# A change to a kernel

A Trainium2 kernel in raw Bass. Each change is traced through the code before it is run; then its result is given, and at the end why.

## The inputs

From the reference program:

~~~python
D_MODEL = 2048
BATCH = 1
SEQ = 256
DEPTH = 2
N_A = DEPTH // 2
N_B = DEPTH - N_A
DA_HEADS = 8
DA_HEAD_DIM = 128
DA_ROT = DA_HEAD_DIM // 4
DA_QKV = 3 * DA_HEADS * 2 * DA_HEAD_DIM
MLA_HEADS = 16
Q_LORA = 384
KV_LORA = 512
QK_NOPE = 128
QK_ROPE = 64
V_DIM = 128
D_FF = 4 * D_MODEL
ROPE_THETA = 500000.0
Q_BLOCK = 128
NORM_EPS = 1e-6
SUBLN_EPS = 1e-5
kernel_name = "yoco_diffattn_mla_hybrid"
_drawn_inputs = setup_inputs
def setup_inputs(seed: int = 0) -> dict:
    key = jax.random.key(seed)
    ks = jax.random.split(key, 24)
    f32 = jnp.float32
    def w(k, shape, fan_in):
        return jax.random.normal(k, shape, f32) * (fan_in ** -0.5)
    def gain(k, shape):
        return 1.0 + 0.02 * jax.random.normal(k, shape, f32)
    return {
        "x": jax.random.normal(ks[0], (BATCH, SEQ, D_MODEL), f32),
        "positions": jnp.broadcast_to(jnp.arange(SEQ, dtype=jnp.int32), (BATCH, SEQ)),
        "a_norm_g": gain(ks[1], (N_A, D_MODEL)),
        "a_w_qkv": w(ks[2], (N_A, D_MODEL, DA_QKV), D_MODEL),
        "a_lambda": 0.1 * jax.random.normal(ks[3], (N_A, 4, DA_HEAD_DIM), f32),
        "a_subln_g": gain(ks[4], (N_A, 2 * DA_HEAD_DIM)),
        "a_w_o": w(ks[5], (N_A, DA_HEADS * 2 * DA_HEAD_DIM, D_MODEL), DA_HEADS * 2 * DA_HEAD_DIM),
        "kv_in_norm_g": gain(ks[6], (D_MODEL,)),
        "w_dkv": w(ks[7], (D_MODEL, KV_LORA + QK_ROPE), D_MODEL),
        "kv_norm_g": gain(ks[8], (KV_LORA,)),
        "w_ukv": w(ks[9], (KV_LORA, MLA_HEADS * (QK_NOPE + V_DIM)), KV_LORA),
        "b_norm_g": gain(ks[10], (N_B, D_MODEL)),
        "b_w_dq": w(ks[11], (N_B, D_MODEL, Q_LORA), D_MODEL),
        "b_q_norm_g": gain(ks[12], (N_B, Q_LORA)),
        "b_w_uq": w(ks[13], (N_B, Q_LORA, MLA_HEADS * (QK_NOPE + QK_ROPE)), Q_LORA),
        "b_w_o": w(ks[14], (N_B, MLA_HEADS * V_DIM, D_MODEL), MLA_HEADS * V_DIM),
        "mlp_norm_g": gain(ks[15], (DEPTH, D_MODEL)),
        "w_up": w(ks[16], (DEPTH, D_MODEL, D_FF), D_MODEL),
        "w_down": w(ks[17], (DEPTH, D_FF, D_MODEL), D_FF),
        "final_norm_g": gain(ks[18], (D_MODEL,)),
    }
def setup_inputs(seed=0):
    import zlib
    import numpy as np
    out = dict(_drawn_inputs(seed))
    spreads = {}
    factors = {'a_subln_g': 4.101,
     'kv_in_norm_g': 8.0,
     'kv_norm_g': 8.0,
     'b_norm_g': 8.0,
     'b_q_norm_g': 8.0,
     'mlp_norm_g': 2.714,
     'final_norm_g': 2.868}
    for name, (base, spread) in spreads.items():
        noise = np.random.default_rng([zlib.crc32(name.encode()), seed]).standard_normal(out[name].shape)
        drawn = base * np.exp(spread * noise) if base else spread * noise
        out[name] = __import__('jax').numpy.asarray(drawn.astype(out[name].dtype))
    for name, factor in factors.items():
        out[name] = (out[name] * factor).astype(out[name].dtype)
    return out
~~~

## The kernel

This version passes the check below. Parts that the changes do not touch are left out, as marked.

~~~python
from contextlib import ExitStack
import concourse.bass as bass
import numpy as np
from concourse import mybir
F32 = mybir.dt.float32
F32R = mybir.dt.float32r
I32 = mybir.dt.int32
ALU = mybir.AluOpType
ACT = mybir.ActivationFunctionType
AX = mybir.AxisListType
P = 128
SEQ, D = 256, 2048
TT = SEQ // P
KC = D // P
NB = 512
DFF = 4 * D
DA_HEADS, DA_DIM, DA_ROT = 8, 128, 32
MLA_HEADS, Q_LORA, KV_LORA, NOPE, ROPE, VDIM = 16, 384, 512, 128, 64, 128
THETA = 500000.0
EPS, SUB_EPS = 1e-6, 1e-5
# ... lines 21 to 25 left out
DA_PAIRS = DA_HEADS // 2
QUARTERS = DFF // D
JB = D // NB
MLA_PAIRS = MLA_HEADS // 2
B_QKV = 0
B_WO = B_QKV + 3 * DA_PAIRS
B_MLP = [B_WO + JB, 0]
# ... lines 33 to 36 left out
B_MLP[1] = B_BWO + JB
B_END = B_MLP[1] + 2 * JB * QUARTERS
U_UP, U_QUARTER = JB, JB + JB // 2
# ... lines 40 to 46 left out
V_INIT, V_WO, V_MLP0, V_BWO, V_MLP1 = 0, 4, 8, 12, 16
# ... lines 48 to 56 left out
def rope_frequencies():
    a = np.float32(THETA) ** (-np.arange(0, DA_ROT, 2, dtype=np.float32) / np.float32(DA_ROT))
    b = np.float32(THETA) ** (-np.arange(0, ROPE, 2, dtype=np.float32) / np.float32(ROPE))
    return np.tile(np.concatenate([a, b]).astype(np.float32)[None], (P, 1))
def trunk(nc, x, positions, a_norm_g, a_w_qkv, a_lambda, a_subln_g, a_w_o, kv_in_norm_g, w_dkv, kv_norm_g,
# ... lines 62 to 70 left out
    out_tok = out[0].rearrange("(t p) n -> p t n", p=P)
    with ExitStack() as ctx:
        def sb(name, shape, dt=F32):
            return ctx.enter_context(nc.sbuf_tensor(name, shape, dt))
        def psum(name, shape):
            return ctx.enter_context(nc.psum_tensor(name, shape, F32))
        def sem(name):
            return ctx.enter_context(nc.semaphore(name))
        xs = sb("xs", [P, TT, D])
        opA = sb("opA", [P, KC, 2, SEQ], F32R)
        opB = sb("opB", [P, KC, 2, SEQ], F32R)
        raw = sb("raw", [P, 4, 4, NB])
        whi = sb("whi", [P, 8, NB], F32R)
        wlo = sb("wlo", [P, 8, NB], F32R)
        stage = sb("stage", [P, TT, NB])
        kv_sb = sb("kv_sb", [P, 2, TT, NB])
# ... lines 87 to 96 left out
        junk = sb("junk", [P, 2, NB])
# ... lines 98 to 104 left out
        cosB, sinB = sb("cosB", [P, TT, ROPE]), sb("sinB", [P, TT, ROPE])
        lam_s = sb("lam_s", [P, 8])
        neg_half = sb("neg_half", [P, 4])
        xss = sb("xss", [P, 5, TT, JB])
# ... lines 109 to 114 stand in the diff
        nmax = sb("nmax", [P, 4, TT])
        bias = sb("bias", [P, 4, TT])
        rowsum = sb("rowsum", [P, 4, TT])
        rinv = sb("rinv", [P, 4, TT])
        rneg = sb("rneg", [P, 4, TT])
        oss = sb("oss", [P, 4])
        oms = sb("oms", [P, 4])
        ors = sb("ors", [P, 4])
# ... lines 123 to 128 stand in the diff
        gain_rows = up_sb[0:G_END, 0, 0, 0:P]
        sq = sq_sb[:].rearrange("p (h f t) -> p h f t", h=2, f=2)
        whi_up = whi[:].rearrange("p (s c) (a n) -> p s (c a) n", s=4, a=2)
        wlo_up = wlo[:].rearrange("p (s c) (a n) -> p s (c a) n", s=4, a=2)
# ... lines 133 to 140 left out
        acc = [psum(f"acc{s}", [P, 2, NB]) for s in range(2)]
        side = [psum(f"side{i}", [P, NB]) for i in range(4)]
        raw_ready = [sem(f"raw_ready{r}") for r in range(4)]
        first_ready = sem("first_ready")
        dq_ready = [sem(f"dq_ready{r}") for r in range(4)]
        x_in = [sem(f"x_in{j}") for j in range(JB)]
        small_in = sem("small_in")
# ... lines 148 to 153 stand in the diff
        gains_ready = sem("gains_ready")
        trig_step = sem("trig_step")
        tables_ready = sem("tables_ready")
        lam_step = sem("lam_step")
        hi_ready = sem("hi_ready")
# ... lines 159 to 170 stand in the diff
        qkT_done = sem("qkT_done")
        qkT_ready = sem("qkT_ready")
        scores_done = sem("scores_done")
        masked = sem("masked")
# ... lines 175 to 199 left out
        latT_done = sem("latT_done")
        latT_hi = sem("latT_hi")
        latT_lo = sem("latT_lo")
# ... lines 203 to 208 stand in the diff
        def _(sp):
            def quad(b, r, src, first=False):
                if not first:
                    sp.wait_ge(lo_ready, 8 * b + 2 * r - 6)
                sp.dma_start(raw[:, r, 0:src.shape[1], 0:src.shape[2]], src).then_inc(raw_ready[r], 16)
# ... lines 214 to 216 left out
            def whole_up(b, w, col):
                for r in range(4):
                    sp.wait_ge(lo_ready, 8 * b + 2 * r - 6)
                    sp.dma_start(raw[:, r].rearrange("p c (a n) -> p (c a) n", a=2),
                                 w[:, 8 * (r % 2):8 * (r % 2) + 8, bass.ds(col + SEQ * (r // 2), SEQ)]).then_inc(raw_ready[r], 16)
            def qkv(p, first):
                if first:
                    sp.dma_start(gain_rows_a, a_norm_g[0].rearrange("(c p) -> c p", p=P)).then_inc(gain_a_in, 16)
                    def small_loads():
                        sp.dma_start(pos_i[:], positions.rearrange("a (t p) -> p (a t)", p=P),
                                      allow_slow_non_contiguous=True).then_inc(small_in, 16)
                        sp.dma_start(invf[:], freqs).then_inc(small_in, 16)
                        sp.dma_start(lam_rows, a_lambda.rearrange("a r n -> (a r n)").partition_broadcast(P).rearrange(
                            "p (r n) -> p r n", r=4)).then_inc(small_in, 16)
                        for row, g in ((G_MLP[0], mlp_norm_g[0]), (G_MLP[1], mlp_norm_g[1]), (G_KVIN, kv_in_norm_g),
                                       (G_B, b_norm_g[0]), (G_KV, kv_norm_g), (G_Q, b_q_norm_g[0]), (G_SUB, a_subln_g[0])):
                            n = g.shape[0] // P
                            sp.dma_start(gain_rows[row - KC:row - KC + n, :], g.rearrange("(c p) -> c p", p=P)).then_inc(gains_in, 16)
                    for j in range(JB):
                        sp.dma_start(xs[:, :, NB * j:NB * j + NB], x_tok[:, :, NB * j:NB * j + NB]).then_inc(x_in[j], 16)
                        if j == JB - 1:
                            small_loads()
                        if j == 0:
                            sp.dma_start(raw[:, 0, 0:2, :], W_QKV[:, 0:2, 0:NB]).then_inc(first_ready, 16)
                            sp.dma_start(raw[:, 0, 2:4, :], W_QKV[:, 2:4, 0:NB]).then_inc(raw_ready[0], 16)
# ... lines 242 to 245 left out
                whole(B_QKV + 3 * p + 1, W_QKV, NB * p + D)
                whole(B_QKV + 3 * p + 2, W_QKV, NB * p + 2 * D)
            qkv(0, True)
            with sp.Fori(1, DA_PAIRS) as p:
                qkv(p, False)
            with sp.Fori(0, JB) as j:
                whole(B_WO + j, W_O, NB * j)
            def mlp(l):
                with sp.Fori(0, QUARTERS) as q:
                    with sp.Fori(0, JB) as j:
                        whole_up(B_MLP[l] + 2 * JB * q + j, W_UP[l], D * q + NB * j)
                    with sp.Fori(0, JB) as j:
                        whole(B_MLP[l] + 2 * JB * q + JB + j, W_DOWN[l], NB * j, row=KC * q)
            mlp(0)
            whole(B_DKV, W_DKV, 0)
            for r in range(4):
                quad(B_RQ, r, W_DKV[:, 4 * r:4 * r + 4, KV_LORA:KV_LORA + ROPE])
                sp.dma_start(raw[:, r, :, ROPE:ROPE + Q_LORA], W_DQ[:, 4 * r:4 * r + 4, :]).then_inc(dq_ready[r], 16)
            with sp.Fori(0, MLA_PAIRS // 2) as g:
                for u in range(2):
                    quad(B_MLA + g, 2 * u, W_UKV[:, :, bass.ds(2 * NB * g + NB * u, NB)])
                    quad(B_MLA + g, 2 * u + 1, W_UQ[:, :, bass.ds(2 * Q_LORA * g + Q_LORA * u, Q_LORA)])
# ... lines 268 to 278 stand in the diff
            nc.gpsimd.memset(ident[:], 0.0).then_inc(const_ready, 1)
            nc.gpsimd.memset(mask[:], 0.0).then_inc(const_ready, 1)
            pool.wait_ge(const_ready, 3)
            nc.gpsimd.affine_select(out=ident[:], in_=ident[:], compare_op=ALU.not_equal, fill=1.0, base=0,
# ... lines 283 to 288 left out
            def stream_scale(t):
                pool.wait_ge(xstat, 2 * t + 2)
                nc.gpsimd.tensor_tensor(rs[:, t, :], xms2[:, t, :], neg_half[:, 0:TT], ALU.pow).then_inc(rs_ready, 1)
            def sub_norm(p):
                pool.wait_ge(oms_ready, p + 1)
                nc.gpsimd.tensor_tensor(ors[:], oms[:], neg_half[:], ALU.pow).then_inc(ors_ready, 1)
            stream_scale(0)
            with pool.Fori(0, DA_PAIRS) as p:
                sub_norm(p)
            stream_scale(2)
# ... lines 299 to 305 stand in the diff
            def wait_bank(s, uses, bank):
                if not (isinstance(uses, int) and uses == 0):
                    pe.wait_ge(drained[s], 2 * uses - 1 + bank)
            def half_tok(b, hf, s, op, n=NB, chunks=2, first=False, last=False, uses=0, urgent=False):
                pe.wait_ge(lo_ready, 8 * b + hf + 1)
                place = 2 * (hf % 4)
                order = [(c, t) for c in range(chunks) for t in range(TT)]
                if urgent and (first or last):
                    order = [(c, t) for t in range(TT) for c in range(chunks)]
                for c, t in order:
                    if first and c == 0:
                        wait_bank(s, uses, t)
                    a_hi, a_lo = (op[c][i][:, P * t:P * t + P] for i in range(2))
                    w_hi, w_lo = whi[:, place + c, 0:n], wlo[:, place + c, 0:n]
                    o = acc[s][:, t, 0:n]
                    mm(o, a_hi, w_hi, start=first and c == 0, stop=False)
                    mm(o, a_hi, w_lo, start=False, stop=False)
                    done = mm(o, a_lo, w_hi, start=False, stop=last and c == chunks - 1)
                    if urgent and last and t == 0 and c == chunks - 1:
                        done.then_inc(bank0_done, 1)
                done.then_inc(pe_halves, 1)
            def chunks_of(buf, c0, n=2):
                return [[buf[:, c0 + c, i, :] for i in range(2)] for c in range(n)]
            def block_tok(b, s, uses, buf, n=NB, ready=None, aside=None, urgent=False):
                for hf in range(8):
                    if ready:
                        ready(hf)
                    half_tok(b, hf, s, chunks_of(buf, 2 * hf), n, first=hf == 0, last=hf == 7, uses=uses,
                             urgent=urgent)
                    if aside and hf in aside:
                        aside[hf]()
            def block_feat(b, uses, ready=None, aside=None):
                for h in range(2):
                    a = acc[1 - h]
                    for g in range(4):
# ... lines 341 to 344 left out
                        for c, f in tiles:
                            if g == 0 and c == 0:
                                wait_bank(1 - h, uses[1 - h], f)
                            mm(a[:, f, :], whi_up[:, g, c, P * f:P * f + P], opA[:, 4 * g + c, :, :],
                               start=g == 0 and c == 0, stop=False, skip_group_check=True)
                        pe.wait_ge(lo_ready, 8 * b + 4 * h + g + 1)
# ... lines 351 to 356 left out
            def transpose_x(v, s=None, uses=None):
                if s is not None:
                    pe.wait_ge(drained[s], 2 * uses)
# ... lines 360 to 409 left out
            def da_values(p, v_drained, banks_read=None):
# ... lines 411 to 413 left out
                for h in range(2):
                    pe.wait_ge(attnT_ready, 2 * p + h + 1)
                    cols = slice(2 * DA_DIM * h, 2 * DA_DIM * (h + 1))
# ... lines 417 to 428 left out
            def opA_ready(first):
                return lambda hf: pe.wait_ge(xT_lo, 4 * (first + hf // 2) + 4)
            def qkv(p, first):
                b = B_QKV + 3 * p
                prev = None if first else p - 1
                if first:
                    block_tok(b, 0, 0, opA, urgent=True, ready=opA_ready(V_INIT), aside={
                        0: lambda: transpose_x_in(1), 1: lambda: transpose_x_in(2), 3: lambda: transpose_x_in(3)})
                else:
                    block_tok(b, 0, 2 * p, opA, urgent=True)
                block_tok(b + 1, 1, p, opA, urgent=True, aside={0: transpose_gains, 5: lambda: transpose_qk(2 * p, 0)} if first else {
# ... lines 440 to 442 left out
                aside = {3: lambda: transpose_qk(2 * p + 1, 2), 5: lambda: da_scores(p, first)}
                if not first:
                    aside[1] = lambda: transpose_o(prev)
                block_tok(b + 2, 0, 2 * p + 1, opA, urgent=True, aside=aside)
# ... lines 447 to 450 left out
            block_tok(B_WO, 1, U_WO[1], opB, ready=lambda hf: pe.wait_ge(opB_lo, 2 * hf + 2), aside={
# ... lines 452 to 454 left out
            def out_proj(b0, uses, v0):
                for j in range(1, JB):
                    s, ps = (j + 1) % 2, j % 2
# ... lines 458 to 463 stand in the diff
                    return [u[s] + U_QUARTER * q + j for s in range(2)]
                def up(q):
                    with pe.Fori(0, JB) as j:
                        block_feat(B_MLP[l] + 2 * JB * q + j, up_uses(q, j))
                def hidden_ready(q):
                    return lambda hf: pe.wait_ge(hid_lo, 2 * JB * (QUARTERS * l + q) + hf + 1)
                for j in range(JB):
                    block_feat(B_MLP[l] + j, up_uses(0, j), ready=None if j else opA_ready(v_in), aside={} if j else {
                        0: lambda: transpose_x(v_in + JB - 1, 0, u[0])})
                with pe.Fori(0, QUARTERS - 1) as q:
                    with pe.Fori(0, JB // 2) as i:
                        for k in range(2):
                            block_tok(B_MLP[l] + 2 * JB * q + JB + 2 * i + k, 1 - k, u[1 - k] + U_QUARTER * q + U_UP + i, opB,
                                      ready=hidden_ready(q))
                    up(q + 1)
# ... lines 479 to 489 stand in the diff
                pe.wait_ge(xT_lo, 4 * (V_MLP0 + JB))
                for k in range(2):
                    for cc in range(2):
# ... lines 493 to 496 left out
            block_tok(B_DKV, 1, U_DKV[1], opA, ready=opA_ready(V_MLP0), aside={
                1: lambda: transpose_x(V_MLP0 + JB - 1, 0, U_DKV[0])})
            block_tok(B_RQ, 0, U_DKV[0], opA, n=ROPE + Q_LORA, aside={2: transpose_ckv})
            def transpose_cq():
                pe.wait_ge(drained[0], 2 * (U_DKV[0] + 1))
                for c in range(3):
                    for t in range(TT):
                        bank, col = (side[3], SEQ * c) if c < 2 else (side[2], SEQ)
                        tr(bank[:, col + P * t:col + P * t + P], kv_sb[:, 1, t, ROPE + P * c:ROPE + P * c + P], ident[:])
# ... lines 506 to 509 left out
            ckvT = chunks_of(opB, 12, 4)
            cqT = chunks_of(opA, 0, 3)
# ... lines 512 to 514 left out
            def half_kv(b, hf, op, first, uses):
                pe.wait_ge(lo_ready, 8 * b + hf + 1)
                place = 2 * (hf % 4)
                for c in range(2):
                    w_hi, w_lo = (w[:, place + c, :].rearrange("p (h a n) -> p h a n", h=2, a=2) for w in (whi, wlo))
                    c_hi, c_lo = op[c]
                    start, end = first and c == 0, not first and c == 1
                    if start:
                        wait_bank(1, uses, 0)
# ... lines 524 to 528 left out
                    if start:
                        wait_bank(1, uses, 1)
                    for t in range(TT):
                        o = acc[1][:, 1, SEQ * t:SEQ * t + SEQ].rearrange("p (h n) -> p h n", h=2)
                        a_hi, a_lo = (v[:, P * t:P * t + P] for v in (c_hi, c_lo))
# ... lines 534 to 609 left out
        def _(act):
            fn = nc.scalar.activation
            def split(b, hf, kind=None):
# ... lines 613 to 622 left out
                if kind in ("dkv", "rq"):
                    for c in range(2):
                        k = 4 * r + c0 + c
                        parts = [(0, NB, G_KVIN)] if kind == "dkv" else [(0, ROPE, G_KVIN), (ROPE, ROPE + Q_LORA, G_B)]
                        for n0, n1, g in parts:
                            done = fn(whi[:, place + c, n0:n1], raw[:, r, c0 + c, n0:n1], ACT.Copy,
                                      scale=gains[:, g + k:g + k + 1])
# ... lines 630 to 641 left out
            def used(b):
                act.wait_ge(pe_halves, 8 * b + 8)
            def x_squares(v, s, uses):
                j = v % JB
                for t in range(TT):
                    act.wait_ge(drained[s], 2 * uses + t - 1)
                    act.wait_ge(xsq, 2 * v + t - 1)
                    fn(junk[:, t, :], xs[:, t, NB * j:NB * j + NB], ACT.Square,
                       accum_out=xss[:, v // JB, t, j:j + 1]).then_inc(xsq, 1)
# ... lines 651 to 659 left out
            def start_tables():
# ... lines 661 to 663 left out
                for tab, k, f0, n, s0, s1 in tables:
                    fn(tab[:, :, 0:n], trig[:, k, :, f0:f0 + n], ACT.Sin, scale=s0)
                    fn(tab[:, :, n:2 * n], trig[:, k, :, f0:f0 + n], ACT.Sin, scale=s1).then_inc(tables_ready, 1)
                act.wait_ge(lam_step, 2)
                fn(lam_s[:, 2:4], lam_s[:, 0:2], ACT.Exp).then_inc(lam_step, 1)
            def start_squares(groups):
                for v in groups:
                    act.wait_ge(x_in[v], 16)
                    for t in range(TT):
                        if v:
                            act.wait_ge(xsq, 2 * v + t - 1)
                        fn(junk[:, t, :], xs[:, t, NB * v:NB * v + NB], ACT.Square,
                           accum_out=xss[:, 0, t, v:v + 1]).then_inc(xsq, 1)
# ... lines 677 to 684 left out
            def drain_scaled(b, s, dst, scale, n=NB):
                act.wait_ge(bank0_done, b + 1)
                for t in range(TT):
                    if t:
                        used(b)
                    fn(dst(t), acc[s][:, t, 0:n], ACT.Copy, scale=scale(t)).then_inc(drained[s], 1)
            def drain_qkv(b, s, dst, i=None):
                act.wait_ge(rs_ready, 1)
                if i is not None and not (isinstance(i, int) and i == 0):
                    act.wait_ge(qkT_done, i)
                drain_scaled(b, s, lambda t: dst[:, t, :], lambda t: rs[:, 0, t:t + 1])
            def copy_qkT(i, dst, b0):
                act.wait_ge(qkT_done, i + 1)
                for k in range(2):
                    fn(dst[:, 2 * k:2 * k + 2, :], side[b0 + k][:].rearrange("p (h t) -> p h t", h=2),
                       ACT.Copy).then_inc(qkT_ready, 1)
# ... lines 701 to 707 left out
            def copy_attnT(heads_before, b0):
                for h in range(2):
                    act.wait_ge(attnT_done, heads_before + h + 1)
                    fn(attnT[:, h, :], side[b0 + h][:, 0:KEYS], ACT.Copy).then_inc(attnT_ready, 1)
            def o_squares(p):
                for h in range(2):
                    act.wait_ge(pv_done, 2 * p + h + 1)
                    for t in range(TT):
                        done = fn(junk[:, h, SEQ * t:SEQ * t + SEQ], side[h][:, SEQ * t:SEQ * t + SEQ], ACT.Square,
                                  accum_out=oss[:, 2 * h + t:2 * h + t + 1])
                done.then_inc(oss_ready, 1)
            def o_scale(p):
                act.wait_ge(ors_ready, p + 1)
                for t in range(TT):
                    done = fn(o_sb[:, 1, t, :], side[1][:, SEQ * t:SEQ * t + SEQ], ACT.Copy,
                              scale=ors[:, 2 + t:3 + t])
                done.then_inc(o_ready[1], 1)
            def o_hi(p):
                for h in range(2):
                    act.wait_ge(oT_done, 2 * p + h + 1)
                    for e in range(2):
                        fn(opB[:, bass.ds(4 * p + 2 * h + e, 1), 0, :], side[h][:, SEQ * e:SEQ * e + SEQ].unsqueeze(1),
                           ACT.Copy, scale=gains[:, G_SUB + e:G_SUB + e + 1]).then_inc(opB_hi, 1)
            def qkv(p, first):
# ... lines 732 to 749 left out
                drain_qkv(b + 2, 0, kv_sb[:, 0])
# ... lines 751 to 760 left out
            def out_proj(b0, uses, v0, gain):
                x_squares(v0, 1, uses[1] + 1)
                for j in range(1, JB):
                    s = (j + 1) % 2
                    body(b0 + j, {4: lambda: x_hi(v0 + j - 1, gain)})
                    x_squares(v0 + j, s, uses[s] + j // 2 + 1)
            out_proj(B_WO, U_WO, V_WO, G_MLP[0])
            def mlp(l, v_in, v_out, nxt, squares_from):
                u = U_MLP[l]
                def cross_terms(b, h):
                    act.wait_ge(pe_halves, 8 * b + 4 * h + 4)
                    fn(up_sb[:, 0], acc[1 - h][:, :, SEQ:2 * SEQ], ACT.Copy).then_inc(cross_done, 1)
                def hid_hi_part(t, j, h):
                    act.wait_ge(sq_done, 2 * t + h + 1)
                    fn(opB[:, bass.ds(4 * j + 2 * h, 2), 0, :], sq[:, h], ACT.Copy).then_inc(hid_hi, 1)
                def up_block(q, j, asides=None):
                    b, t = B_MLP[l] + 2 * JB * q + j, JB * (QUARTERS * l + q) + j
# ... lines 778 to 785 left out
                with act.Fori(0, QUARTERS - 1) as q:
                    with act.Fori(0, JB) as j:
                        body(B_MLP[l] + 2 * JB * q + JB + j)
# ... lines 789 to 791 left out
                for j in range(JB):
                    s = (j + 1) % 2
                    asides = {}
                    if v_out is not None and j:
                        asides[4] = lambda: x_hi(v_out + j - 1, None)
                    if l == 1 and j == JB - 1:
                        for hf in range(3, 8):
# ... lines 799 to 805 stand in the diff
                used(b)
                for t in range(TT):
                    fn(dst[:, t, 0:n], acc[s][:, t, 0:n], ACT.Copy, scale=rs[:, 2, t:t + 1]).then_inc(drained[s], 1)
                for t in range(TT):
# ... lines 810 to 812 left out
                    fn(junk[:, t, 0:n - c0], dst[:, t, c0:n], ACT.Square,
                       accum_out=lss[:, k, t:t + 1]).then_inc(lat_ss, 1)
            def ckv_scaled():
                act.wait_ge(lat_rs, 1)
                for t in range(TT):
                    fn(stage[:, t, :], stage[:, t, :], ACT.Copy, scale=lrs[:, 0, t:t + 1]).then_inc(ckv_ready, 1)
            def latent_hi(buf, c0, n, bank, gain, done_at):
                act.wait_ge(latT_done, done_at)
                for c in range(n):
                    b, col = bank(c)
                    fn(buf[:, c0 + c, 0, :], b[:, col:col + SEQ], ACT.Copy,
                       scale=gains[:, gain + c:gain + c + 1]).then_inc(latT_hi, 1)
            body(B_DKV, {4: lambda: x_hi(V_MLP0 + JB - 1, None)}, kind="dkv", nxt="rq")
            latent(0, B_DKV, 1, stage, KV_LORA, 0)
            body(B_RQ, {3: ckv_scaled, 5: lambda: latent_hi(opB, 12, 4, lambda c: (side[c // 2], SEQ * (c % 2)), G_KV, 2)},
                 kind="rq", nxt="mla")
            latent(1, B_RQ, 0, kv_sb[:, 1], ROPE + Q_LORA, ROPE)
            act.wait_ge(latT_done, 3)
            act.wait_ge(krz_clear, 1)
            for h in range(2):
                half = slice(ROPE * h, ROPE * h + ROPE)
                fn(krz[half, h, :], side[2][half, 0:SEQ], ACT.Copy).then_inc(krT_ready, 1)
            latent_hi(opA, 0, 3, lambda c: (side[3], SEQ * c) if c < 2 else (side[2], SEQ), G_Q, 3)
            def mla_drain_kv(b, hf, par):
                act.wait_ge(pe_halves, 8 * b + hf + 1)
                fn(kT[:, 0:2, :], acc[1][:, 0, :].rearrange("p (h t) -> p h t", h=2), ACT.Copy).then_inc(drained[1], 1)
                fn(kv_sb[:, par, :, 0:2 * VDIM], acc[1][:, 1, :].rearrange("p (t n) -> p t n", t=TT),
                   ACT.Copy).then_inc(drained[1], 1)
            def mla_drain_q(b, hf):
                act.wait_ge(pe_halves, 8 * b + hf + 1)
                for t in range(TT):
                    fn(stage[:, t, 0:Q_LORA], acc[0][:, t, 0:Q_LORA], ACT.Copy,
                       scale=lrs[:, 1, t:t + 1]).then_inc(drained[0], 1)
            def mla_copies(p):
                act.wait_ge(qkT_done, 2 * DA_PAIRS + 2 * p + 1)
                fn(qT[:, 0:2, :], side[0][:].rearrange("p (h t) -> p h t", h=2), ACT.Copy).then_inc(qkT_ready, 1)
                act.wait_ge(qkT_done, 2 * DA_PAIRS + 2 * p + 2)
                fn(qT[:, 2, :], side[2][:, 0:SEQ], ACT.Copy).then_inc(qkT_ready, 1)
            def mla_exps(p):
                exps(4 * DA_PAIRS + 2 * p, (0, 1), (0, 1), MLA_SCALE)
            def mla_hi(p):
                act.wait_ge(pv_done, DA_HEADS + p + 1)
                fn(opB[:, bass.ds(2 * p, 2), 0, :], side[1][:].rearrange("p (h t) -> p h t", h=2),
                   ACT.Copy).then_inc(opB_hi, 1)
# ... lines 857 to 886 left out
                mla_exps(last_pair)
                mla_hi(last_pair - 1)
            body(B_BWO, {3: lambda: mla_copies(last_pair), 5: mla_exps_and_hi, 7: mla_rest})
            out_proj(B_BWO, U_BWO, V_BWO, G_MLP[1])
# ... lines 891 to 901 stand in the diff
            def split(b, hf, kind=None):
                r = hf // 2
                c0, place = 2 * (hf % 2), 2 * (hf % 4)
                dve.wait_ge(hi_ready, 8 * b + hf + 1)
                if kind in ("dkv", "rq"):
                    for c in range(2):
                        k = 4 * r + c0 + c
                        parts = [(0, NB, G_KVIN)] if kind == "dkv" else [(0, ROPE, G_KVIN), (ROPE, ROPE + Q_LORA, G_B)]
                        for n0, n1, g in parts:
                            done = stt(out=wlo[:, place + c, n0:n1], in0=raw[:, r, c0 + c, n0:n1],
                                       scalar=gains[:, g + k:g + k + 1], in1=whi[:, place + c, n0:n1].bitcast(F32),
                                       op0=ALU.mult, op1=ALU.subtract)
                else:
                    n, ch = (Q_LORA, 2 - hf % 2) if kind == "mla" and r % 2 else (NB, 2)
                    done = tt_(wlo[:, place:place + ch, 0:n], raw[:, r, c0:c0 + ch, 0:n],
                               whi[:, place:place + ch, 0:n].bitcast(F32), ALU.subtract)
                done.then_inc(lo_ready, 1)
# ... lines 919 to 926 left out
            def used(b):
                dve.wait_ge(pe_halves, 8 * b + 8)
            def x_lo(v, gain):
                j = v % JB
                for k in range(2):
                    dve.wait_ge(xT_hi, 4 * v + 2 * k + 2)
                    for cc in range(2):
                        c = JB * j + 2 * k + cc
                        src, hi = side[2 * (v % 2) + k][:, SEQ * cc:SEQ * cc + SEQ], opA[:, c, 0, :].bitcast(F32)
                        if gain is None:
                            tt_(opA[:, c, 1, :], src, hi, ALU.subtract).then_inc(xT_lo, 1)
                        else:
                            stt(out=opA[:, c, 1, :], in0=src, scalar=gains[:, gain + c:gain + c + 1], in1=hi,
                                op0=ALU.mult, op1=ALU.subtract).then_inc(xT_lo, 1)
            def stream_stats(t, squared):
                dve.wait_ge(xsq, 2 * JB * (t + 1))
                nc.vector.tensor_reduce(xms[:, t, :], xss[:, t, :, :], AX.X, ALU.add).then_inc(xstat, 1)
                dve.wait_ge(xstat, 2 * t + 1)
                ts_(xms2[:, t, :], xms[:, t, :], 1.0 / D, EPS, ALU.mult, ALU.add).then_inc(xstat, 1)
                if squared:
                    dve.wait_ge(xstat, 2 * t + 2)
                    nc.vector.reciprocal(rs[:, t, :], xms2[:, t, :]).then_inc(rs_ready, 1)
# ... lines 949 to 953 left out
            def angles():
                dve.wait_ge(small_in, 48)
                tt_(lam_rows[:, 0:4:2, :], lam_rows[:, 0:4:2, :], lam_rows[:, 1:4:2, :], ALU.mult).then_inc(lam_step, 1)
                step(nc.vector.tensor_copy(pos_f[:], pos_i[:]))
                dve.wait_ge(lam_step, 1)
                nc.vector.tensor_reduce(lam_s[:, 0:2], lam_rows[:, 0:4:2, :], AX.X, ALU.add).then_inc(lam_step, 1)
# ... lines 960 to 981 left out
            def start_lambda():
                dve.wait_ge(lam_step, 3)
                tt_(lam_s[:, 4:5], lam_s[:, 3:4], lam_s[:, 2:3], ALU.subtract).then_inc(lam_step, 1)
                dve.wait_ge(lam_step, 4)
                ts_(lam_s[:, 5:6], lam_s[:, 4:5], LAM_INIT, None, ALU.subtract).then_inc(lam_step, 1)
# ... lines 987 to 990 left out
            def other_gains():
                dve.wait_ge(gains_t, 2)
                nc.vector.tensor_copy(gains[:, KC:G_SUB], side[3][:, 0:G_SUB - KC]).then_inc(gains_ready, 1)
                ts_(gains[:, G_SUB:G_END], side[3][:, G_SUB - KC:G_END - KC], 1.0 - LAM_INIT, None,
                    ALU.mult).then_inc(gains_ready, 1)
# ... lines 996 to 1000 left out
            def rotate(view, cos, sin, heads, width, i, dest=None):
# ... lines 1002 to 1008 left out
                tt_(a, view, b(cos, 0, width), ALU.mult).then_inc(rope_parts, 1)
                tt_(c[:, :, :, 0:h], view[:, :, :, h:width], b(sin, 0, h), ALU.mult).then_inc(rope_parts, 1)
                tt_(c[:, :, :, h:width], view[:, :, :, 0:h], b(sin, h, width), ALU.mult).then_inc(rope_parts, 1)
                dve.wait_ge(rope_parts, 3 * i + 3)
                if dest is None:
                    tt_(view, a, c, ALU.add).then_inc(roped, 1)
                else:
                    shape = [P, TT, 2, width]
                    tt_(dest.rearrange("p t (h w) -> p t h w", h=2), a.to_broadcast(shape), c.to_broadcast(shape),
                        ALU.add).then_inc(roped, 1)
# ... lines 1019 to 1024 left out
            def softmax_bias(maps_before, m, bank, scale):
                dve.wait_ge(scores_done, maps_before + m + 1)
                tt_(prob[:, m, :], bank[:, 0:KEYS], mask[:], ALU.add).then_inc(masked, 1)
                dve.wait_ge(masked, maps_before + m + 1)
                nc.vector.tensor_reduce(nmax[:, m, 0:1], prob[:, m, 0:P], AX.X, ALU.max)
                nc.vector.tensor_reduce(nmax[:, m, 1:2], prob[:, m, P:KEYS], AX.X, ALU.max).then_inc(maxed, 1)
                dve.wait_ge(maxed, maps_before + m + 1)
                ts_(bias[:, m, :], nmax[:, m, :], -scale, None, ALU.mult).then_inc(bias_ready, 1)
# ... lines 1033 to 1035 left out
            def da_weights(p):
# ... lines 1037 to 1039 left out
                ts_(rneg[:], rinv[:], neg_lam, None, ALU.mult).then_inc(rneg_ready, 1)
                tiles = [(h, t, c0, c1) for h in range(2) for t, (c0, c1) in enumerate(((0, P), (P, KEYS)))]
                for h, t, c0, c1 in tiles:
                    ts_(prob[:, 2 * h, c0:c1], prob[:, 2 * h, c0:c1], rinv[:, 2 * h, t:t + 1], None,
                        ALU.mult).then_inc(half_attn, 1)
                dve.wait_ge(rneg_ready, p + 1)
                for k, (h, t, c0, c1) in enumerate(tiles):
                    dve.wait_ge(half_attn, 4 * p + k + 1)
                    stt(out=attn[:, h, c0:c1], in0=prob[:, 2 * h + 1, c0:c1], scalar=rneg[:, 2 * h + 1, t:t + 1],
                        in1=prob[:, 2 * h, c0:c1], op0=ALU.mult, op1=ALU.add).then_inc(attn_ready, 1)
            def o_means(p):
                dve.wait_ge(oss_ready, p + 1)
                ts_(oms[:], oss[:], 1.0 / (2 * DA_DIM), SUB_EPS, ALU.mult, ALU.add).then_inc(oms_ready, 1)
# ... lines 1053 to 1085 left out
            body(B_WO, {3: lambda: da_weights(last), 6: mean_and_scale, 7: lambda: o_lo(last)})
            def add_product(b, s, uses, cols):
                used(b)
                for t in range(TT):
                    tt_(xs[:, t, cols], acc[s][:, t, :], xs[:, t, cols], ALU.add).then_inc(drained[s], 1)
            def out_proj(b0, uses, v0, gain):
                add_product(b0, 1, uses[1], slice(0, NB))
                for j in range(1, JB):
                    s = (j + 1) % 2
                    body(b0 + j, {4: lambda: x_lo(v0 + j - 1, gain)})
                    add_product(b0 + j, s, uses[s] + j // 2, slice(NB * j, NB * j + NB))
            out_proj(B_WO, U_WO, V_WO, G_MLP[0])
            def mlp(l, v_in, v_out, nxt):
                u = U_MLP[l]
                def square_up(q, j, h):
                    t, s = JB * (QUARTERS * l + q) + j, 1 - h
                    dve.wait_ge(cross_done, 2 * t + h + 1)
                    tt_(up_sb[:, 1], acc[s][:, :, 0:SEQ], up_sb[:, 0], ALU.add).then_inc(drained[s], 2)
                    dve.wait_ge(drained[s], 2 * (u[s] + U_QUARTER * q + j + 1))
                    stt(out=sq[:, h], in0=up_sb[:, 1], scalar=0.0, in1=up_sb[:, 1], op0=ALU.max,
                        op1=ALU.mult).then_inc(sq_done, 1)
                    dve.wait_ge(hid_hi, 2 * t + h + 1)
                    tt_(opB[:, bass.ds(4 * j + 2 * h, 2), 1, :], sq[:, h],
                        opB[:, bass.ds(4 * j + 2 * h, 2), 0, :].bitcast(F32), ALU.subtract).then_inc(hid_lo, 1)
# ... lines 1110 to 1125 stand in the diff
                    up_block(0, j, {} if j else {
                        3: lambda: x_lo(v_in + JB - 1, G_MLP[l]), 5: lambda: stream_stats(2 * l + 1, True)})
                with dve.Fori(0, QUARTERS - 1) as q:
                    with dve.Fori(0, JB // 2) as i:
                        for k in range(2):
                            b, s = B_MLP[l] + 2 * JB * q + JB + 2 * i + k, 1 - k
                            body(b)
                            add_scaled(b, s, 2 * (u[s] + U_QUARTER * q + U_UP + i), bass.ds(NB * (2 * i + k), NB))
# ... lines 1134 to 1136 left out
                for j in range(JB):
                    b, s = B_MLP[l] + 2 * JB * q + JB + j, (j + 1) % 2
                    asides = {}
                    if v_out is not None and j:
                        asides[4] = lambda: x_lo(v_out + j - 1, None)
                    if l == 1 and j == JB - 1:
                        for hf in range(3, 8):
# ... lines 1144 to 1156 stand in the diff
            mlp(0, V_WO, V_MLP0, "dkv")
            def latent_stats(k, width):
                dve.wait_ge(lat_ss, 2 * k + 2)
                ts_(lms[:, k, :], lss[:, k, :], 1.0 / width, EPS, ALU.mult, ALU.add).then_inc(lat_ms, 1)
            def latent_lo(buf, c0, n, bank, before, gain):
                for c in range(n):
                    dve.wait_ge(latT_hi, before + min(n, 2 * (c // 2) + 2))
                    b, col = bank(c)
                    stt(out=buf[:, c0 + c, 1, :], in0=b[:, col:col + SEQ], scalar=gains[:, gain + c:gain + c + 1],
                        in1=buf[:, c0 + c, 0, :].bitcast(F32), op0=ALU.mult, op1=ALU.subtract).then_inc(latT_lo, 1)
            body(B_DKV, {4: lambda: x_lo(V_MLP0 + JB - 1, None), 5: lambda: stream_stats(2, False)}, kind="dkv",
                 nxt="rq")
            latent_stats(0, KV_LORA)
            body(B_RQ, {5: lambda: latent_lo(opB, 12, 4, lambda c: (side[c // 2], SEQ * (c % 2)), 0, G_KV)},
# ... lines 1171 to 1173 left out
            rotate(kv_sb[:, 1, :, 0:ROPE].unsqueeze(2), cosB, sinB, 1, ROPE, 2 * DA_PAIRS, stage[:, :, 0:2 * ROPE])
# ... lines 1175 to 1184 left out
            def mla_weights(p):
# ... lines 1186 to 1188 left out
                for h in range(2):
                    for t, (c0, c1) in enumerate(((0, P), (P, KEYS))):
                        ts_(attn[:, h, c0:c1], prob[:, h, c0:c1], rinv[:, h, t:t + 1], None,
                            ALU.mult).then_inc(attn_ready, 1)
            def mla_lo(p):
                dve.wait_ge(opB_hi, 4 * DA_PAIRS + p + 1)
                tt_(opB[:, bass.ds(2 * p, 2), 1, :], side[1][:].rearrange("p (h t) -> p h t", h=2),
                    opB[:, bass.ds(2 * p, 2), 0, :].bitcast(F32), ALU.subtract).then_inc(opB_lo, 1)
# ... lines 1197 to 1213 left out
                mla_pair(g, 1, 2 * g + 1)
            mla_pair(MLA_PAIRS // 2 - 1, 0, MLA_PAIRS - 2)
            mla_pair(MLA_PAIRS // 2 - 1, 1, MLA_PAIRS - 1, nxt=None)
            last_pair = MLA_PAIRS - 1
# ... lines 1218 to 1228 stand in the diff
def kernel(**inputs):
    import concourse.bacc as _bacc
    from concourse.bass_utils import run_bass_kernel_spmd as _run
    nc = _bacc.Bacc("TRN2", target_bir_lowering=False, num_devices=1)
    arrays, args = {}, []
    for name in _INS:
        a = np.ascontiguousarray(inputs[name])
# ... lines 1236 to 1239 left out
    args.append(nc.dram_tensor("out_0", (1, SEQ, D), F32, kind="ExternalOutput").ap())
# ... lines 1241 to 1243 left out
~~~

## The check

Each version is built for the chip and then run in the instruction-level simulator with its race detector on. The run must end, and the outputs must be finite and agree with the reference within bounds. A version can fail by a data race, a semaphore race, a deadlock, NaN or inf, wrong values, a read of memory that it has not written, or a refusal by the build. The simulator fills memory that was never written with NaN and refuses most reads of bytes that still belong to an earlier tile.

## Change 1, to the kernel above

~~~diff
--- before.py
+++ after.py
@@ -109,6 +109,7 @@
         xms = sb("xms", [P, 5, TT])
         xms2 = sb("xms2", [P, 5, TT])
         rs = sb("rs", [P, 5, TT])
+        xss_most = sb("xss_most", [P, TT])
         lss = sb("lss", [P, 2, TT])
         lms = sb("lms", [P, 2, TT])
         lrs = sb("lrs", [P, 2, TT])
@@ -123,6 +124,7 @@
         qT = qkT[:, 0, :].rearrange("p (h t) -> p h t", h=4)
         kT = qkT[:, 1, :].rearrange("p (h t) -> p h t", h=4)
         g_out = qkT[:].rearrange("p a n -> p (a n)")
+        y_first = kv_sb[:]
         y_sb = [kv_sb[:, 0], kv_sb[:, 1], stage[:], o_sb[:].rearrange("p h t (a n) -> p (h t a) n", a=1).rearrange(
             "p (t k) n -> p t (k n)", t=TT)]
         gain_rows_a = up_sb[0:KC, 0, 0, P:2 * P]
@@ -148,6 +150,7 @@
         gain_a_in = sem("gain_a_in")
         gains_in = sem("gains_in")
         g_out_in = sem("g_out_in")
+        g_out_ready = sem("g_out_ready")
         out_done = sem("out_done")
         const_ready = sem("const_ready")
         gains_t = sem("gains_t")
@@ -159,12 +162,14 @@
         lo_ready = sem("lo_ready")
         pe_halves = sem("pe_halves")
         bank0_done = sem("bank0_done")
+        last_tile = sem("last_tile")
         drained = [sem(f"drained{s}") for s in range(2)]
         xT_done = sem("xT_done")
         xT_hi = sem("xT_hi")
         xT_lo = sem("xT_lo")
         xsq = sem("xsq")
         xstat = sem("xstat")
+        x_last = sem("x_last")
         rs_ready = sem("rs_ready")
         rope_parts = sem("rope_parts")
         roped = sem("roped")
@@ -203,6 +208,7 @@
         krT_ready = sem("krT_ready")
         krz_clear = sem("krz_clear")
         xg_ready = sem("xg_ready")
+        y2_ready = sem("y2_ready")
         out_ready = [sem("out_ready0"), sem("out_ready1")]
         block = ctx.enter_context(nc.Block())
         @block.sync
@@ -268,11 +274,12 @@
             with sp.Fori(0, JB) as j:
                 whole(B_BWO + j, W_BO, NB * j)
             mlp(1)
-            for j in range(JB):
-                for t in range(TT):
-                    sp.wait_ge(out_ready[t], j + 1)
-                sp.dma_start(out_tok[:, :, NB * j:NB * j + NB], y_sb[j]).then_inc(out_done, 16)
-            sp.wait_ge(out_done, 16 * JB)
+            for t in range(TT):
+                sp.wait_ge(out_ready[t], 2)
+                sp.dma_start(out_tok[:, t, 0:2 * NB].rearrange("p (j n) -> p j n", j=2), y_first[:, :, t, :]).then_inc(out_done, 16)
+                sp.wait_ge(out_ready[t], 3)
+                sp.dma_start(out_tok[:, t, 3 * NB:4 * NB], y_sb[3][:, t, :]).then_inc(out_done, 16)
+            sp.wait_ge(out_done, 16 * 3 * TT)
         @block.gpsimd
         def _(pool):
             nc.gpsimd.memset(neg_half[:], -0.5).then_inc(const_ready, 1)
@@ -299,7 +306,6 @@
             for k in range(2):
                 pool.wait_ge(lat_ms, k + 1)
                 nc.gpsimd.tensor_tensor(lrs[:, k, :], lms[:, k, :], neg_half[:, 0:TT], ALU.pow).then_inc(lat_rs, 1)
-            stream_scale(4)
         @block.tensor
         def _(pe):
             mm, tr = nc.tensor.matmul, nc.tensor.transpose
@@ -458,6 +464,20 @@
                     block_tok(b0 + j, s, uses[s] + j // 2, opB, aside={
                         1: lambda: transpose_x(v0 + j - 1, ps, uses[ps] + (j - 1) // 2 + 1)})
             out_proj(B_WO, U_WO, V_WO)
+            def last_block(b, s, uses):
+                for hf in range(4):
+                    half_tok(b, hf, s, chunks_of(opB, 2 * hf), first=hf == 0, uses=uses, urgent=True)
+                for t in range(TT):
+                    for hf in range(4, 8):
+                        pe.wait_ge(lo_ready, 8 * b + hf + 1)
+                        for c in range(2):
+                            a_hi, a_lo = (opB[:, 2 * hf + c, i, P * t:P * t + P] for i in range(2))
+                            w_hi, w_lo = whi[:, 2 * (hf % 4) + c, :], wlo[:, 2 * (hf % 4) + c, :]
+                            o = acc[s][:, t, :]
+                            mm(o, a_hi, w_hi, start=False, stop=False)
+                            mm(o, a_hi, w_lo, start=False, stop=False)
+                            done = mm(o, a_lo, w_hi, start=False, stop=hf == 7 and c == 1)
+                    done.then_inc(last_tile, 1)
             def mlp(l, v_in, v_out):
                 u = U_MLP[l]
                 def up_uses(q, j):
@@ -479,11 +499,14 @@
                 q = QUARTERS - 1
                 for j in range(JB):
                     s, ps = (j + 1) % 2, j % 2
+                    if l == 1 and j == JB - 1:
+                        last_block(B_MLP[l] + 2 * JB * q + JB + j, s, u[s] + U_QUARTER * q + U_UP + j // 2)
+                        continue
                     aside = {}
                     if v_out is not None and j:
                         aside[1] = lambda: transpose_x(v_out + j - 1, ps, u[ps] + U_QUARTER * q + U_UP + (j - 1) // 2 + 1)
                     block_tok(B_MLP[l] + 2 * JB * q + JB + j, s, u[s] + U_QUARTER * q + U_UP + j // 2, opB,
-                              ready=hidden_ready(q), aside=aside, urgent=l == 1 and j == JB - 1)
+                              ready=hidden_ready(q), aside=aside)
             mlp(0, V_WO, V_MLP0)
             def transpose_ckv():
                 pe.wait_ge(ckv_ready, TT)
@@ -799,7 +822,12 @@
                             split(B_MLP[l] + 2 * JB * q + JB + j, hf)
                     else:
                         body(B_MLP[l] + 2 * JB * q + JB + j, asides, nxt=nxt if j == JB - 1 else None)
-                    x_squares(squares_from + j, s, u[s] + U_QUARTER * q + U_UP + j // 2 + 1)
+                    if l == 0 or j < JB - 1:
+                        x_squares(squares_from + j, s, u[s] + U_QUARTER * q + U_UP + j // 2 + 1)
+            def last_squares(t):
+                act.wait_ge(x_last, t + 1)
+                act.wait_ge(xsq, 2 * (V_MLP1 + JB - 1) + t - 1)
+                fn(junk[:, t, :], xs[:, t, D - NB:D], ACT.Square, accum_out=xss[:, 4, t, JB - 1:JB]).then_inc(xsq, 1)
             mlp(0, V_WO, V_MLP0, "dkv", V_MLP0)
             def latent(k, b, s, dst, n, c0):
                 act.wait_ge(rs_ready, 3)
@@ -891,11 +919,15 @@
             act.wait_ge(opB_lo, 4 * DA_PAIRS + MLA_PAIRS)
             act.dma_start(g_out, final_norm_g.partition_broadcast(P)).then_inc(g_out_in, 16)
             mlp(1, V_BWO, None, None, V_MLP1)
-            act.wait_ge(rs_ready, 5)
-            for j in range(JB):
-                act.wait_ge(xg_ready, 2 * j + 1)
-                fn(y_sb[j][:, 0, :], y_sb[j][:, 0, :], ACT.Copy,
-                   scale=rs[:, 4, 0:1]).then_inc(out_ready[0], 1)
+            last_squares(0)
+            for t in range(TT):
+                act.wait_ge(rs_ready, 5 + t)
+                act.wait_ge(xg_ready, 5 + t)
+                fn(y_sb[2][:, t, :], y_sb[2][:, t, :], ACT.Copy, scale=rs[:, 4, t:t + 1]).then_inc(y2_ready, 1)
+                act.wait_ge(y2_ready, t + 1)
+                act.dma_start(out_tok[:, t, 2 * NB:3 * NB], y_sb[2][:, t, :]).then_inc(out_done, 16)
+                if t == 0:
+                    last_squares(1)
         @block.vector
         def _(dve):
             tt_, ts_, stt = nc.vector.tensor_tensor, nc.vector.tensor_scalar, nc.vector.scalar_tensor_tensor
@@ -1110,16 +1142,11 @@
                 def up_block(q, j, asides=None):
                     body(B_MLP[l] + 2 * JB * q + j, {**(asides or {}), 7: lambda: square_up(q, j, 0)})
                     square_up(q, j, 1)
-                def add_scaled(b, s, prior, cols, urgent=False):
-                    if urgent:
-                        dve.wait_ge(bank0_done, B_WO + 1)
-                    else:
-                        used(b)
+                def add_scaled(b, s, prior, cols):
+                    used(b)
                     dve.wait_ge(drained[s], prior)
                     dve.wait_ge(rs_ready, 2 * l + 2)
                     for t in range(TT):
-                        if urgent and t:
-                            used(b)
                         stt(out=xs[:, t, cols], in0=acc[s][:, t, :], scalar=rs[:, 2 * l + 1, t:t + 1],
                             in1=xs[:, t, cols], op0=ALU.mult, op1=ALU.add).then_inc(drained[s], 1)
                 for j in range(JB):
@@ -1144,13 +1171,12 @@
                             split(b, hf)
                     else:
                         body(b, asides, nxt=nxt if j == JB - 1 else None)
-                    end = l == 1 and j == JB - 1
-                    add_scaled(b, s, 2 * (u[s] + U_QUARTER * q + U_UP + j // 2), slice(NB * j, NB * j + NB), urgent=end)
+                    if l == 1 and j == JB - 1:
+                        continue
+                    add_scaled(b, s, 2 * (u[s] + U_QUARTER * q + U_UP + j // 2), slice(NB * j, NB * j + NB))
                     if l == 1:
-                        dve.wait_ge(g_out_in, 16)
+                        dve.wait_ge(g_out_ready, 1)
                         for t in range(TT):
-                            if t and end:
-                                stream_stats(4, False)
                             dve.wait_ge(drained[s], 2 * (u[s] + U_QUARTER * q + U_UP + j // 2) + t + 1)
                             tt_(y_sb[j][:, t, :], xs[:, t, NB * j:NB * j + NB],
                                 g_out[:, NB * j:NB * j + NB], ALU.mult).then_inc(xg_ready, 1)
@@ -1218,11 +1244,27 @@
             body(B_BWO, {4: lambda: mla_softmax(last_pair), 5: lambda: mla_weights(last_pair),
                          6: lambda: mla_lo(last_pair - 1), 7: lambda: mla_lo(last_pair)})
             out_proj(B_BWO, U_BWO, V_BWO, G_MLP[1])
+            dve.wait_ge(g_out_in, 16)
+            ts_(g_out, g_out, float(np.sqrt(D)), None, ALU.mult).then_inc(g_out_ready, 1)
             mlp(1, V_BWO, None, None)
-            dve.wait_ge(rs_ready, 5)
-            for j in range(JB):
-                dve.wait_ge(xg_ready, 2 * j + 2)
-                ts_(y_sb[j][:, 1, :], y_sb[j][:, 1, :], rs[:, 4, 1:2], None, ALU.mult).then_inc(out_ready[1], 1)
+            cols = slice(D - NB, D)
+            dve.wait_ge(xsq, 2 * (V_MLP1 + JB - 1))
+            nc.vector.tensor_reduce(xms[:, 4, :], xss[:, 4, :, 0:JB - 1], AX.X, ALU.add).then_inc(xstat, 1)
+            dve.wait_ge(xstat, 9)
+            ts_(xss_most[:], xms[:, 4, :], D * EPS, None, ALU.add).then_inc(xstat, 1)
+            for t in range(TT):
+                dve.wait_ge(last_tile, t + 1)
+                stt(out=xs[:, t, cols], in0=acc[0][:, t, :], scalar=rs[:, 3, t:t + 1], in1=xs[:, t, cols], op0=ALU.mult,
+                    op1=ALU.add).then_inc(x_last, 1)
+                dve.wait_ge(x_last, t + 1)
+                tt_(y_sb[3][:, t, :], xs[:, t, cols], g_out[:, cols], ALU.mult).then_inc(xg_ready, 1)
+                dve.wait_ge(xsq, 2 * (V_MLP1 + JB - 1) + t + 1)
+                dve.wait_ge(xstat, 10)
+                ts_(xms2[:, 4, t:t + 1], xss[:, 4, t, JB - 1:JB], xss_most[:, t:t + 1], None, ALU.add).then_inc(xstat, 1)
+                dve.wait_ge(rs_ready, 5 + t)
+                dve.wait_ge(xg_ready, 2 * (JB - 1) + t + 1)
+                for j in (0, 1, 3):
+                    ts_(y_sb[j][:, t, :], y_sb[j][:, t, :], rs[:, 4, t:t + 1], None, ALU.mult).then_inc(out_ready[t], 1)
 _INS = ["x", "positions", "a_norm_g", "a_w_qkv", "a_lambda", "a_subln_g", "a_w_o", "kv_in_norm_g", "w_dkv",
         "kv_norm_g", "w_ukv", "b_norm_g", "b_w_dq", "b_q_norm_g", "b_w_uq", "b_w_o", "mlp_norm_g", "w_up", "w_down",
         "final_norm_g"]
~~~

### Trace

1. Hunks in order.
- Adds SBUF `xss_most` [P, TT], 8 bytes per partition.
- Names `y_first = kv_sb[:]`, [P, 2, TT, NB].
- Adds semaphores `g_out_ready`, `last_tile`, `x_last`, `y2_ready`.
- SP output: six transfers over both queues instead of four, waiting `out_ready[t]` 2 and 3, then `out_done` 96.
- Pool: `stream_scale(4)` is deleted and nothing is added.
- PE: `last_block` for the final down block (acc[0], `last_tile`), without `bank0_done` and with only four `pe_halves`.
- ACT: the last `x_squares` becomes `last_squares(t)`. The output tail waits `rs_ready` 5+t, scales `y_sb[2]` and issues its DMA.
- DVE: `add_scaled` loses `urgent`; the last block leaves the loop by `continue`; `g_out` is prescaled by sqrt(D); a new tail writes `xms2[:, 4, t]` and waits `rs_ready` 5+t.

2. Space and names. `xss_most` adds 8 bytes, and its only writer is the DVE `ts_` that follows the reduce. `y_first[:, :, t, :]` is [P, 2, NB], which matches the DRAM side rearranged to `p j n` with j=2. The operands agree in shape.

3. `g_out` prescale. ACT issues the gain DMA after `opB_lo`. DVE waits `g_out_in` 16, scales in place and increments `g_out_ready`, and the first product waits `g_out_ready` 1. The arithmetic intended is (sum + D*EPS)^-0.5 * sqrt(D), which equals (mean + EPS)^-0.5. The values would be right if rs slot 4 held the power -0.5 of `xms2` slot 4.

4. PE `last_block`. B is the last block, with s = (3+1)%2 = 0. Halves 0 to 3 go through `half_tok`, giving `pe_halves` 8B+1 to 8B+4. `last` is false, so `bank0_done` is untouched. Then t=0 runs hf 4..7 and increments `last_tile` to 1; t=1 does the same and reaches 2. Weight places are 2*(hf%4), so halves 4..7 reuse the places of halves 0..3. A splitter for half 7 would need at most 8B+4 before overwriting place 6, and that value is produced. The wait inside `split` is in left-out lines. Does anything need 8B+8? The printed users were `used(b)` in `add_scaled` and the last `x_squares`, and both are gone for this block. `hidden_ready` is missing here, but blocks j=0..2 on the same PE queue already waited for all eight `hid_lo` values. No stall arises on PE.

5. Bank use. DVE reads `acc[0][:, 0]` after `last_tile` 1 while PE writes `acc[0][:, 1]`. Each is [P, 512] fp32, one 2 KiB bank, so the banks differ. The Trainium skill's page on PSUM says to attach the increment to the matmul itself, or to put it on a drain, and `done.then_inc(last_tile, 1)` is on the matmul. The read of bank 1 waits for 2. No collision.

6. Does the DVE `stt` on `xs[:, t, cols]` follow the previous quarter's write? That write incremented `drained[0]` in quarter 2, j=3. In quarter 3, j=1 the same DVE queue waited `drained[0]` for a prior value covering it, and later for the t+1 values. Ordered. `rs[:, 3]` was covered by `rs_ready` 4 in `add_scaled` for j=0.

7. `xsq` counts. V_MLP1 = 16, so the last group is v=19. Groups up to v=18 bring `xsq` to 38. DVE waits 2*19 = 38 and reduces columns 0..2. `last_squares(0)` waits `x_last` 1 and `xsq` 37, then raises 39. DVE waits 39 for t=0. This is satisfied.

8. `xstat` counts. `stream_stats` for t=0..3 gives 2 each, so 8. The new reduce makes 9 and DVE waits 9. `xss_most` makes 10 and DVE waits 10. The `xms2[:, 4, 0:1]` write makes 11. For t=1 it would become 12. Who waits for 11? In the printed code, nobody does.

9. `rs_ready` counts, following the deleted line. Printed increments:
- `stream_scale(0)`, pool: 1.
- `stream_stats(1, True)`, reciprocal: 2.
- `stream_scale(2)`, pool: 3.
- `stream_stats(3, True)`: 4.

The constants agree: `drain_qkv` waits 1, `mlp(0)` waits 2, `latent` waits 3, `mlp(1)` waits 4, and the old tail waited 5, supplied by `stream_scale(4)`. The new tail has a wait for 5 and, for t=1, a wait for 6. Is there a replacement producer? The pool hunk goes from the `lat_rs` line straight to `@block.tensor`. The DVE tail increments `x_last`, `xg_ready`, `xstat` and `out_ready`, and ACT increments `xsq`, `y2_ready` and `out_done`. None writes `rs[:, 4, :]` and none increments `rs_ready`. Left-out lines are unchanged, so an unseen extra increment would have had to exist before; the sequence of waits 1 to 5 leaves no sign of one, and 6 would still be lacking.

10. Following the queues from there. ACT: `last_squares(0)` completes, then `act.wait_ge(rs_ready, 5)` sees 4 and stays. DVE: for t=0 it finishes `stt`, the gain product and `xms2`, then `dve.wait_ge(rs_ready, 5)` also stays. SP: `out_ready[0]` is 0 and it waits for 2. PE finishes `last_tile` 2 and pool has ended. Three queues are blocked with no running instruction that could release them.

11. Remaining places. `xg_ready` is 6 after j=0..2, so ACT's 5+t points at `y_sb[2]` row t, and DVE's 7+t at `y_sb[3]` row t. `out_done` would be 2*3*16 = 96, equal to the final wait. ACT would reach its DMA through `y2_ready` t+1, which is fed by its own copy. These close and are never exercised past the stuck wait.

12. Weighing. No printed access earlier in the run is left unordered and no operand looks illegal. The missing producer of `rs_ready` 5 holds on every schedule, because the semaphore can never leave 4. The power step that turned `xms2` slot 4 into `rs` slot 4 went with `stream_scale(4)`, while its consumers stayed. The forecast is a hang in the output tail, with ACT and DVE both at `rs_ready` 5 and SP at `out_ready[0]`.

Verdict before the run: it deadlocks (chance of passing: 2 in 100).

### Result

The version deadlocked.

~~~text
DeadlockException: Deadlock detected!
simulate(): machine quiescent with 5 timeline(s) still parked — deadlock:
  The program has branches, so an instruction said to be still to come may never run.
  Core 0: ACT is stuck at I-8517 (EventSemaphore, just before kernel.py:926): rs_ready (Sem138) is 4 and must be >= 5. Everything found on this core that adds to it has run; DVE I-10137 (Reciprocal, kernel.py:980) is the last in program order.
  Core 0: DVE is stuck at I-10613 (EventSemaphore, just before kernel.py:1267): rs_ready (Sem138) is 4 and must be >= 5. Everything found on this core that adds to it has run; DVE I-10137 (Reciprocal, kernel.py:980) is the last in program order.
  Core 0: PL is stuck at I-10643 (EventSemaphore, just after kernel.py:308): barrier_Pool_Activation_PE_DVE_SP_gather (Sem96) is 1 and must be >= 4. SP I-10640 (Drain, just after kernel.py:281) would add 1, but comes 5 instructions after I-589, where SP is stuck; 2 more instructions would add to it.
  Core 0: PE is stuck at I-10637 (EventSemaphore, just after kernel.py:479): barrier_Pool_Activation_PE_DVE_SP_release (Sem97) is 0 and must be >= 1. PL I-10644 (EventSemaphore) would add 4, but comes 1 instruction after I-10643, where PL is stuck.
  Core 0: SP is stuck at I-589 (DMACopy, kernel.py:279): out_ready0 (Sem178) is 0 and must be >= 2. DVE I-10614 (TensorScalarPtr, kernel.py:1267) would add 1, but comes 1 instruction after I-10613, where DVE is stuck; 2 more instructions would add to it.
~~~

## Trying a fix

Step 9 found it: rs_ready stays at 4, so ACT I-8517 and DVE I-10613 cannot reach 5, and SP I-589 waits for out_ready0. Pool must supply the power per row, since `xms2[:, 4, t:t + 1]` raises xstat to 11 and then 12.

~~~diff
--- before.py
+++ after.py
@@ -307,4 +307,7 @@
                 pool.wait_ge(lat_ms, k + 1)
                 nc.gpsimd.tensor_tensor(lrs[:, k, :], lms[:, k, :], neg_half[:, 0:TT], ALU.pow).then_inc(lat_rs, 1)
+            for t in range(TT):
+                pool.wait_ge(xstat, 11 + t)
+                nc.gpsimd.tensor_tensor(rs[:, 4, t:t + 1], xms2[:, 4, t:t + 1], neg_half[:, 0:1], ALU.pow).then_inc(rs_ready, 1)
         @block.tensor
         def _(pe):
~~~

xstat 11 releases the first power and rs_ready 5; DVE then finishes row 0 and produces xstat 12, which yields rs_ready 6. Each power touches its own column, and every later increment follows the counted one. No memory is added. The tail past the old stuck wait has never run, so a race in its output transfers is the remaining risk; the recounted numbers make that small. Chance of passing: 90 in 100.

The patched version passed the check.

The run confirms the repair: every wait in the output tail was met, the values agreed and no race was reported; the patched version was not run on a chip. The patch cures the fault and keeps the whole change. It adds no more order than the two consumers need. "Pool must supply the power" is too strong about the engine: a producer is needed, and another queue that computes the same power and raises `rs_ready` would serve.

## Why change 1 failed

A wait for a count needs increments that add up to it in all, made already or still to come from something that can run; that only four of `rs_ready` were left rests on the code and the message. The Trainium skill's page on debugging hangs lists unsatisfiable semaphore waits as a cause, so a chip would hang too (not run). Before the change, `stream_stats(4, False)` fed `stream_scale(4)`, which wrote `rs[:, 4, :]` and gave the fifth increment.

The trace in hindsight. The forecast was right, by the real cause. Step 9 decided it, and step 8 had already found that nobody waits for `xstat` 11, the value from which the patched version starts its power.

Step 4 is false in "The printed users were `used(b)` in `add_scaled` and the last `x_squares`": `x_squares` waits on `drained[s]` and `xsq`, not on `pe_halves`. Its conclusion stands. Step 10 is false in "Three queues are blocked": five are parked, Pool and PE being held at the closing barrier.

The first run settles step 9's doubt about an unseen producer. Step 4 left the wait inside `split` to left-out lines; that run got past it, since ACT and DVE reached the tail. The run of the patched version bears out step 11, whose counts had not been exercised before.

To carry over. When a change deletes a producer call on one engine and rewrites the tail that consumed it on others, count every remaining increment of that semaphore against each new wait value, and name who now writes the buffer it guarded.
